# A change to a kernel

A Trainium2 kernel in Tile. Each change is traced through the code before it is run; then its result is given, and at the end why.

## The reference

~~~python
import jax, jax.numpy as jnp
from jax import lax
import numpy as np
D_MODEL = 1024
BATCH = 1
SEQ = 2048
DEPTH = 1
D_MIX = D_MODEL
D_CONV = D_MIX // 2
CONV_HEADS = 8
CONV_WIDTH = 3
D_POOL = D_MIX - D_CONV
POOL_WINDOWS = (2, 4, 8, 16)
N_POOL_GROUPS = len(POOL_WINDOWS)
D_POOL_GROUP = D_POOL // N_POOL_GROUPS
D_IN_PROJ = 3 * D_CONV + D_POOL
N_EXPERT_GROUPS = 4
EXPERTS_PER_GROUP = 8
N_EXPERTS = N_EXPERT_GROUPS * EXPERTS_PER_GROUP
TOP_K = 2
D_EXPERT = D_MODEL // 2
EXPERT_BLOCK = 128
D_PLE = 256
DEEPNORM_ALPHA = (2 * DEPTH) ** 0.25
DEEPNORM_BETA = (8 * DEPTH) ** -0.25
LN_EPS = 1e-5
kernel_name = "hybrid_conv_pool_hmoe_encoder"
def _layernorm(x, g, b):
    xf = x.astype(jnp.float32)
    mu = jnp.mean(xf, axis=-1, keepdims=True)
    var = jnp.mean(jnp.square(xf - mu), axis=-1, keepdims=True)
    y = (xf - mu) * lax.rsqrt(var + LN_EPS)
    return (y * g.astype(jnp.float32) + b.astype(jnp.float32)).astype(x.dtype)
def _centred_mean_minus_self(u, window):
    S = u.shape[1]
    left = window // 2
    right = window - 1 - left
    cs = jnp.cumsum(u, axis=1)
    cs0 = jnp.pad(cs, ((0, 0), (1, 0), (0, 0)))
    cs_ext = jnp.pad(cs0, ((0, 0), (left, right), (0, 0)), mode="edge")
    hi = cs_ext[:, window:window + S]
    lo = cs_ext[:, :S]
    t = jnp.arange(S)
    cnt = (jnp.minimum(t + right + 1, S) - jnp.maximum(t - left, 0)).astype(jnp.float32)
    return (hi - lo) / cnt[None, :, None] - u
def _hybrid_mixer(xn, w_in, b_in, conv_w, pool_w, pool_scale, w_o):
    B, S, _ = xn.shape
    z = xn @ w_in + b_in
    h = z[..., :D_CONV]
    gate_b = z[..., D_CONV:2 * D_CONV]
    gate_c = z[..., 2 * D_CONV:3 * D_CONV]
    u = z[..., 3 * D_CONV:]
    v = gate_c * h
    v = lax.conv_general_dilated(
        v, conv_w[:, None, :], window_strides=(1,), padding=((1, 1),),
        dimension_numbers=("NWC", "WIO", "NWC"), feature_group_count=D_CONV)
    y_conv = gate_b * v
    ug = u.astype(jnp.float32).reshape(B, S, N_POOL_GROUPS, D_POOL_GROUP)
    pooled = jnp.stack(
        [_centred_mean_minus_self(ug[:, :, g], w) for g, w in enumerate(POOL_WINDOWS)],
        axis=2).astype(xn.dtype)
    y_pool = jnp.einsum("bsgc,gcd->bsgd", pooled, pool_w).reshape(B, S, D_POOL) * pool_scale
    return jnp.concatenate([y_conv, y_pool], axis=-1) @ w_o
def _hierarchical_moe(xn, w_rg, b_rg, w_re, b_re, w1, w3, w2):
    B, S, D = xn.shape
    N = B * S
    xf = xn.reshape(N, D)
    x32 = xf.astype(jnp.float32)
    g_probs = jax.nn.softmax(x32 @ w_rg.astype(jnp.float32) + b_rg.astype(jnp.float32), axis=-1)
    g_sel = jnp.argmax(g_probs, axis=-1)
    g_w = jnp.take_along_axis(g_probs, g_sel[:, None], axis=1)[:, 0]
    e_logits = jnp.einsum("nd,gde->nge", x32, w_re.astype(jnp.float32)) + b_re.astype(jnp.float32)
    e_logits = jnp.take_along_axis(e_logits, g_sel[:, None, None], axis=1)[:, 0]
    top_val, top_idx = lax.top_k(e_logits, TOP_K)
    top_w = jax.nn.softmax(top_val, axis=-1) * g_w[:, None]
    expert_id = (g_sel[:, None] * EXPERTS_PER_GROUP + top_idx).reshape(-1).astype(jnp.int32)
    token_id = jnp.repeat(jnp.arange(N, dtype=jnp.int32), TOP_K)
    gate_w = top_w.reshape(-1)
    A = N * TOP_K
    n_slots = -(-(A + N_EXPERTS * (EXPERT_BLOCK - 1)) // EXPERT_BLOCK) * EXPERT_BLOCK
    n_blocks = n_slots // EXPERT_BLOCK
    order = jnp.argsort(expert_id)
    e_sorted = expert_id[order]
    counts = jnp.bincount(expert_id, length=N_EXPERTS).astype(jnp.int32)
    start = jnp.cumsum(counts) - counts
    padded = (counts + EXPERT_BLOCK - 1) // EXPERT_BLOCK * EXPERT_BLOCK
    padded_end = jnp.cumsum(padded)
    padded_start = padded_end - padded
    rank = jnp.arange(A, dtype=jnp.int32) - start[e_sorted]
    dest = padded_start[e_sorted] + rank
    slot_token = jnp.full((n_slots,), N, jnp.int32).at[dest].set(token_id[order])
    slot_w = jnp.zeros((n_slots,), jnp.float32).at[dest].set(gate_w[order])
    block_starts = jnp.arange(n_blocks, dtype=jnp.int32) * EXPERT_BLOCK
    block_expert = jnp.minimum(jnp.searchsorted(padded_end, block_starts, side="right"),
                               N_EXPERTS - 1).astype(jnp.int32)
    x_pad = jnp.concatenate([xf, jnp.zeros((1, D), xf.dtype)], axis=0)
    xs = x_pad[slot_token].reshape(n_blocks, EXPERT_BLOCK, D)
    def expert_block(args):
        xb, e = args
        hb = jax.nn.silu(xb @ w1[e]) * (xb @ w3[e])
        return hb @ w2[e]
    ys = lax.map(expert_block, (xs, block_expert)).reshape(n_slots, D)
    ys = ys * slot_w.astype(ys.dtype)[:, None]
    out = jax.ops.segment_sum(ys, slot_token, num_segments=N + 1)[:N]
    return out.reshape(B, S, D)
def setup_inputs(seed: int = 0) -> dict:
    key = jax.random.key(seed)
    ks = jax.random.split(key, 32)
    L, D = DEPTH, D_MODEL
    def nrm(k, shape, scale):
        return jax.random.normal(k, shape, jnp.float32) * scale
    return {
        "x": nrm(ks[0], (BATCH, SEQ, D), 1.0),
        "p": nrm(ks[1], (DEPTH, BATCH, SEQ, D_PLE), 1.0),
        "ln0_g": 1.0 + nrm(ks[2], (D,), 0.02),
        "ln0_b": nrm(ks[3], (D,), 0.02),
        "w_in": nrm(ks[4], (L, D, D_IN_PROJ), D ** -0.5),
        "b_in": nrm(ks[5], (L, D_IN_PROJ), 0.02),
        "conv_w": nrm(ks[6], (L, CONV_WIDTH, D_CONV), CONV_WIDTH ** -0.5),
        "pool_w": nrm(ks[7], (L, N_POOL_GROUPS, D_POOL_GROUP, D_POOL_GROUP), D_POOL_GROUP ** -0.5),
        "pool_scale": 1.0 + nrm(ks[8], (L, D_POOL), 0.02),
        "w_o": nrm(ks[9], (L, D_MIX, D), DEEPNORM_BETA * D_MIX ** -0.5),
        "ln1_g": 1.0 + nrm(ks[10], (L, D), 0.02),
        "ln1_b": nrm(ks[11], (L, D), 0.02),
        "w_router_group": nrm(ks[12], (L, D, N_EXPERT_GROUPS), D ** -0.5),
        "b_router_group": nrm(ks[13], (L, N_EXPERT_GROUPS), 0.01),
        "w_router_expert": nrm(ks[14], (L, N_EXPERT_GROUPS, D, EXPERTS_PER_GROUP), D ** -0.5),
        "b_router_expert": nrm(ks[15], (L, N_EXPERT_GROUPS, EXPERTS_PER_GROUP), 0.01),
        "w1": nrm(ks[16], (L, N_EXPERTS, D, D_EXPERT), D ** -0.5),
        "w3": nrm(ks[17], (L, N_EXPERTS, D, D_EXPERT), D ** -0.5),
        "w2": nrm(ks[18], (L, N_EXPERTS, D_EXPERT, D), DEEPNORM_BETA * D_EXPERT ** -0.5),
        "w_ple_gate": nrm(ks[19], (L, D, D), D ** -0.5),
        "b_ple_gate": nrm(ks[20], (L, D), 0.02),
        "w_ple_proj": nrm(ks[21], (L, D_PLE, D), DEEPNORM_BETA * D_PLE ** -0.5),
        "ln2_g": 1.0 + nrm(ks[22], (L, D), 0.02),
        "ln2_b": nrm(ks[23], (L, D), 0.02),
    }
def reference(x, p, ln0_g, ln0_b, w_in, b_in, conv_w, pool_w, pool_scale, w_o,
              ln1_g, ln1_b, w_router_group, b_router_group, w_router_expert,
              b_router_expert, w1, w3, w2, w_ple_gate, b_ple_gate, w_ple_proj,
              ln2_g, ln2_b):
    x = _layernorm(x, ln0_g, ln0_b)
    for i in range(DEPTH):
        mix = _hybrid_mixer(x, w_in[i], b_in[i], conv_w[i], pool_w[i], pool_scale[i], w_o[i])
        x = _layernorm(DEEPNORM_ALPHA * x + mix, ln1_g[i], ln1_b[i])
        ffn = _hierarchical_moe(x, w_router_group[i], b_router_group[i], w_router_expert[i],
                                b_router_expert[i], w1[i], w3[i], w2[i])
        ple = jax.nn.sigmoid(x @ w_ple_gate[i] + b_ple_gate[i]) * (p[i] @ w_ple_proj[i])
        x = _layernorm(DEEPNORM_ALPHA * x + ffn + ple, ln2_g[i], ln2_b[i])
    return x
_drawn_inputs = setup_inputs
def setup_inputs(seed=0):
    import zlib
    import numpy as np
    out = dict(_drawn_inputs(seed))
    spreads = {}
    factors = {'b_in': 14.907,
     'pool_scale': 16.711,
     'b_router_group': 26.774,
     'b_router_expert': 21.541,
     'b_ple_gate': 29.364,
     'ln2_g': 22.755,
     'ln2_b': 23.357,
     'ln0_b': 4.147}
    for name, (base, spread) in spreads.items():
        noise = np.random.default_rng([zlib.crc32(name.encode()), seed]).standard_normal(out[name].shape)
        drawn = base * np.exp(spread * noise) if base else spread * noise
        out[name] = __import__('jax').numpy.asarray(drawn.astype(out[name].dtype))
    for name, factor in factors.items():
        out[name] = (out[name] * factor).astype(out[name].dtype)
    return out
~~~

## The kernel

This version passes the check below. Parts that the changes do not touch are left out, as marked.

~~~python
from collections import deque
from contextlib import ExitStack
import concourse.bass as bass
import concourse.tile as tile
from concourse import mybir
from concourse._compat import with_exitstack
F32 = mybir.dt.float32
F32R = mybir.dt.float32r
BF = mybir.dt.bfloat16
I32 = mybir.dt.int32
AF = mybir.ActivationFunctionType
OP = mybir.AluOpType
AX = mybir.AxisListType
N = 2048
D = 1024
KD = D // 128
NT = N // 128
CH = 512
NCK = N // CH
EPS = 1e-5
ALPHA = 2.0 ** 0.25
NE = 32
NF, NR, NY = 26, 9, 12
NZ = 6
ZW = 544
CAPS = [320, 256] + [192] * 10 + [128] * 20
FULL = [c // 128 for c in CAPS]
HALF = [c % 128 // 64 for c in CAPS]
FCUM = [sum(FULL[:r]) for r in range(NE + 1)]
HCUM = [sum(HALF[:r]) for r in range(NE + 1)]
HROW = FCUM[NE] * 128
NB = FCUM[NE] + (HCUM[NE] + 1) // 2
def most_further_blocks():
    best = 0
    for m in range(1, NE + 1):
        need = [0] * m
        for r in range(m - 1, -1, -1):
            need[r] = max(CAPS[r] + 1, need[r + 1] if r + 1 < m else 0)
        left = 2 * N - sum(need)
        if left >= 0 and need[0] <= N:
            best = max(best, sum(-(-(need[r] - CAPS[r]) // 128) for r in range(m)) + left // 128 + m)
    return best
NOV = most_further_blocks()
def interleave(a, b):
    out = []
    for i, v in enumerate(a):
        out.append(v)
        out += b[i * len(b) // len(a):(i + 1) * len(b) // len(a)]
    return out
MANY = [r for r in range(NE) if CAPS[r] > 128]
ORDER = interleave(MANY, [r for r in range(NE) if CAPS[r] <= 128])
class Slots:
    def __init__(self, *parts):
        self.runs, n = [], 0
        for m in parts:
            self.runs.append((n, m))
            n += m
        self.age = {i: i - n for i in range(n)}
        self.clock = 0
        self.limit = 999
    def places(self, m, align, late):
        n = sum(n for _, n in self.runs)
        for first, size in self.runs:
            for i in range(first, first + size - m + 1, align):
                if (late or i + m <= self.limit) and all(i + j in self.age for j in range(m)):
                    packed = self.limit < n and m == 1 and i < self.limit
                    yield i < self.limit, -i if packed else max(self.age[i + j] for j in range(m)), i
    def get(self, m=1, align=1, late=False):
        best = min(self.places(m, align, late), default=None)
        assert best is not None, "no free slot"
        i = best[2]
        for j in range(m):
            del self.age[i + j]
        return i
    def has(self, m=1, align=1, late=False):
        return next(self.places(m, align, late), None) is not None
    def add(self, first, n):
        self.runs.append((first, n))
        for i in range(first, first + n):
            self.age[i] = self.clock
    def drop(self, first, n):
        self.runs.remove((first, n))
        for i in range(first, first + n):
            del self.age[i]
    def free(self, i, m=1):
        for j in range(m):
            assert i + j not in self.age
            self.clock += 1
            self.age[i + j] = self.clock
class Parts:
    def __init__(self):
        self.parts = []
    def add(self, view, first, n):
        self.parts.append((view, first, n))
    def __getitem__(self, key):
        p, q, *rest = key
        lo = q.start if isinstance(q, slice) else q
        for view, first, n in reversed(self.parts):
            if first <= lo < first + n:
                q = slice(lo - first, q.stop - first) if isinstance(q, slice) else lo - first
                return view[(p, q, *rest)]
        raise IndexError(lo)
class Background:
    def __init__(self):
        self.jobs = []
    def add(self, gen, rate=1.0):
        self.jobs.append([gen, rate, 0.0])
    def step(self):
        for job in list(self.jobs):
            job[2] += job[1]
            while job[2] >= 1.0:
                job[2] -= 1.0
                if next(job[0], DONE) is DONE:
                    self.jobs.remove(job)
                    break
    def forget(self, gen):
        self.jobs = [job for job in self.jobs if job[0] is not gen]
    def drain(self):
        while self.jobs:
            self.step()
DONE = object()
def wait(slots, m=1, align=1, keep=0, late=False):
    n = 0
    while len(slots.age) < m + keep or not slots.has(m, align, late):
        n += 1
        assert n < 10000, "no slot"
        yield
@with_exitstack
def hybrid_conv_pool_hmoe_encoder(ctx, tc, x, p, ln0_g, ln0_b, w_in, b_in, conv_w, pool_w, pool_scale,
# ... lines 130 to 132 left out
    consts = ctx.enter_context(tc.tile_pool(name="consts", bufs=1))
    psum = ctx.enter_context(tc.tile_pool(name="psum", bufs=1, space=bass.MemoryType.PSUM))
    FB, RB = Parts(), Parts()
    FB.add(consts.tile([128, NF, 1024], F32R, name="FB"), 0, NF)
    RB.add(consts.tile([128, NR, 1024], F32, name="RB"), 0, NR)
    region = tc.tile_pool(name="region", bufs=1)
    FB.add(region.__enter__().tile([128, NY, 1024], F32R, name="FY"), NF, NY)
    ZB = consts.tile([128, NZ, ZW], F32, name="ZB")
    PS = psum.tile([128, 8, 512], F32, name="PS")
    SF, SR, SZ, SP = Slots(NF, NY), Slots(NR), Slots(NZ), Slots(8)
    def dram(name, shape):
        return nc.dram_tensor(name, shape, F32, kind="Internal").ap()
# ... lines 145 to 147 left out
    yd = dram("yd", ((NB + NOV) * 128, D))
    def flat(ap, *shape):
        step, dims = 1, []
        for s in reversed(shape):
            dims.insert(0, [step, s])
            step *= s
        return bass.AP(tensor=ap.tensor, offset=ap.offset, ap=dims)
    xf, outf = flat(x, N, D), flat(out, N, D)
    win = flat(w_in, D, 2 * D)
    wof = flat(w_o, D, D)
    def mm3(o, ah, al, bh, bl, start, stop):
        nc.tensor.matmul(o, ah, bh, start=start, stop=False)
        nc.tensor.matmul(o, ah, bl, start=False, stop=False)
        nc.tensor.matmul(o, al, bh, start=False, stop=stop)
    def bcast(ap, n):
        return bass.AP(tensor=ap.tensor, offset=ap.offset, ap=[[0, 128], [1, n]])
    ident = consts.tile([128, 128], F32, name="ident")
# ... lines 165 to 168 left out
    nc.vector.tensor_scalar(ident, ioi, 0.0, None, op0=OP.is_equal)
    SZ.free(io)
    mhalf = consts.tile([128, 4], F32, name="mhalf")
    nc.gpsimd.memset(mhalf, -0.5)
    stats = consts.tile([128, 8, 12], F32, name="stats")
    mv = consts.tile([128, 8, 2], F32, name="mv")
    rstd = consts.tile([128, 8], F32, name="rstd")
    nbias = consts.tile([128, 8], F32, name="nbias")
    halo = consts.tile([128, 4, 19], F32, name="halo")
    colsT = consts.tile([128, 32], F32, name="colsT")
    inv = consts.tile([128, 4, 16], F32, name="inv")
# ... lines 180 to 188 left out
    def logits_wait():
        need("logits3")
        yield
    def run(gen):
        for _ in gen:
            bg.step()
    def ln_stats(v):
        s = turn[0] = (turn[0] + 1) % 8
        nc.vector.bn_stats(stats[:, s, 0:6], v[:, 0:512])
        nc.vector.bn_stats(stats[:, s, 6:12], v[:, 512:1024])
        nc.vector.bn_aggr(mv[:, s], stats[:, s])
        nc.gpsimd.tensor_scalar(rstd[:, s:s + 1], mv[:, s, 1:2], EPS, None, op0=OP.add)
        nc.gpsimd.tensor_tensor(rstd[:, s:s + 1], rstd[:, s:s + 1], mhalf[:, 0:1], op=OP.pow)
        return s
    def ln_apply(v, s, g, b):
        nc.vector.scalar_tensor_tensor(v, v, mv[:, s, 0:1], g, op0=OP.subtract, op1=OP.mult)
        nc.vector.scalar_tensor_tensor(v, v, rstd[:, s:s + 1], b, op0=OP.mult, op1=OP.add)
    def split(hi, lo, src, eng=nc.vector):
        nc.scalar.copy(hi, src)
        eng.tensor_sub(lo, src, hi)
    def transpose8(src):
        b = SP.get(2, 2)
        v = PS[:, b:b + 2].rearrange("p a (k t) -> p (a k) t", t=128)
        for k in range(KD):
            nc.tensor.transpose(v[:, k], src[:, k * 128:(k + 1) * 128], ident)
        return b, v
    gr0, br0 = SR.get(), SR.get()
    xin = {}
    def load_x(t):
        xin[t] = SR.get()
        nc.sync.dma_start(RB[:, xin[t]], xf[t * 128:(t + 1) * 128, :])
# ... lines 220 to 222 left out
        hi = SF.get(4)
        yield from wait(SF, 4)
        lo = SF.get(4)
# ... lines 226 to 228 left out
        def fin(t):
            q = t % 4
            nc.gpsimd.dma_start(x0d[t * 128:(t + 1) * 128, :], RB[:, xin[t]])
            yield from wait(SP, 2, 2)
            b, v = transpose8(RB[:, xin[t]])
            yield
            split(vh[:, :, q * 128:(q + 1) * 128], vl[:, :, q * 128:(q + 1) * 128], v)
            SP.free(b, 2)
            SR.free(xin.pop(t))
            yield
        ts = range(4 * c, 4 * c + 4)
# ... lines 240 to 276 left out
        last = c == 2 * s + 1
# ... lines 278 to 363 left out
        j, t0, n, ph, pl = pend.popleft()
# ... lines 365 to 404 left out
    def load_wo():
        for k in range(KD):
# ... lines 407 to 409 left out
            yield
            yield from wait(SF, late=True)
            hi = SF.get(late=True)
            yield from wait(SF, late=True)
            lo = SF.get(late=True)
            split(FB[:, hi], FB[:, lo], RB[:, r])
# ... lines 416 to 418 left out
    def after(n, gen):
        for _ in range(n):
            yield
        yield from gen
    zero_rows = list(range(HROW + HCUM[NE] * 64, (NB + NOV) * 128, 128))
    jobs = {}
    def start(name, gen, rate):
        jobs[name] = gen
        bg.add(gen, rate)
    def need(name):
        if name in jobs:
            gen = jobs.pop(name)
            n = 0
            while next(gen, DONE) is not DONE:
                n += 1
                if n > 40:
                    bg.step()
            bg.forget(gen)
# ... lines 437 to 490 left out
    brc = consts.tile([128, 1], F32, name="brc")
# ... lines 492 to 494 left out
    L = SR.get()
    LG = RB[:, L, :NT * 36].rearrange("p (t e) -> p t e", e=36)
    yT, xr = {}, {}
    def load_y(t):
# ... lines 499 to 506 left out
        yield
        yield from wait(SF, late=True)
        hi = SF.get(late=True)
        yield from wait(SF, late=True)
        lo = SF.get(late=True)
        split(FB[:, hi], FB[:, lo], RB[:, r])
# ... lines 513 to 516 left out
    def chunk_views(c):
        h, l = x1T[c]
        return [FB[:, q:q + 4].rearrange("p a (k t) -> p (a k) t", t=CH) for q in (h, l)]
# ... lines 520 to 538 left out
        while c not in x1T:
# ... lines 540 to 563 left out
    def router(c):
        vh, vl = chunk_views(c)
        b = SP.get()
        for k in range(KD):
            mm3(PS[:, b], wrhv[:, k], wrlv[:, k], vh[:, k], vl[:, k], k == 0, k == KD - 1)
            yield
        start(f"logits{c}", logits(c, b), 1.0)
# ... lines 571 to 584 left out
    def iota(name, shape, pattern, base=0, mult=0, dt=F32):
        v = consts.tile([128] + shape, dt, name=name)
        nc.gpsimd.iota(v, pattern=pattern, base=base, channel_multiplier=mult,
                       allow_small_or_imprecise_dtypes=True)
        return v
# ... lines 590 to 596 left out
    before = consts.tile([128, 128], BF, name="before")
    nc.vector.tensor_scalar(before, jpv, 0.0, None, op0=OP.is_gt)
    SZ.free(jp)
    ones = consts.tile([128, 128], BF, name="ones")
    nc.vector.memset(ones, 1.0)
    OH = consts.tile([128, 3, NT, NE], BF, name="OH")
    GW = consts.tile([128, 2, NT], F32, name="GW")
    SLF = consts.tile([128, 2, NT], F32, name="SLF")
    SLI = consts.tile([128, 2, NT], I32, name="SLI")
    BLK = consts.tile([128, 2, NT], F32, name="BLK")
    POS = consts.tile([128, 2, NT], F32, name="POS")
    TBI = consts.tile([128, NB], I32, name="TBI")
    TBH = consts.tile([64, NB - FCUM[NE]], I32, name="TBH")
    EOR = consts.tile([128, NE], I32, name="EOR")
    sm = RB[:, L, 576:736]
    e32 = RB[:, L, 576:896].rearrange("p (i e) -> p i e", e=NE)
    OEND = consts.tile([128, NE], F32, name="OEND")
    novi = consts.tile([128, 1], I32, name="novi")
    ctr = consts.tile([128, 1], F32, name="ctr")
    def first_max(dst, val, best, n):
        nc.vector.tensor_tensor(dst, val, best[:, :, None].to_broadcast([128, 4, n]), op=OP.is_ge)
        nc.vector.tensor_tensor(dst, dst, down[:, None, 8 - n:8].to_broadcast([128, 4, n]), op=OP.mult)
        nc.vector.tensor_reduce(best, dst, axis=AX.X, op=OP.max)
        nc.vector.tensor_tensor(dst, dst, best[:, :, None].to_broadcast([128, 4, n]), op=OP.is_equal)
    def expm(dst, tmp):
        nc.scalar.activation(dst, dst, AF.Tanh, scale=0.5)
        nc.vector.tensor_scalar(tmp, dst, -1.0, 1.0, op0=OP.mult, op1=OP.add)
        nc.vector.reciprocal(tmp, tmp)
        nc.vector.scalar_tensor_tensor(dst, dst, 1.0, tmp, op0=OP.add, op1=OP.mult)
    def route(c):
        T = slice(4 * c, 4 * c + 4)
# ... lines 628 to 655 left out
        nc.scalar.activation(d, d, AF.Tanh, scale=0.5)
# ... lines 657 to 666 left out
    def table(dst, rk, cum, shift, tmp):
        val = cum[shift:shift + NE]
        slope = [val[i + 1] - val[i] for i in range(NE - 1)]
        nc.vector.tensor_scalar(dst, rk, float(slope[0]), float(val[0]), op0=OP.mult, op1=OP.add)
        for i in range(1, NE - 1):
            if slope[i] != slope[i - 1]:
                nc.vector.tensor_scalar(tmp, rk, -float(i), 0.0, op0=OP.add, op1=OP.max)
                nc.vector.scalar_tensor_tensor(dst, tmp, float(slope[i] - slope[i - 1]), dst, op0=OP.mult, op1=OP.add)
    def dispatch():
        yield from wait(SP, 2, 2, keep=1)
        b0 = SP.get(2, 2)
        b1, b2 = SP.get(), b0 + 1
# ... lines 679 to 780 left out
        nc.vector.tensor_copy(TBH, PS[64:128, b2, FCUM[NE]:NB])
        SP.free(b2)
        yield
    w1f, w3f, w2f = flat(w1, NE, D, 512), flat(w3, NE, D, 512), flat(w2, NE, 512, D)
    wpg, wpp, pf = flat(w_pg, D, D), flat(w_pp, 256, D), flat(p, N, 256)
    wt = {}
    raws = deque()
    def expert_src(reg, i):
        if i < 8:
            f, k = (w1f, w3f)[i // 4], 2 * (i % 4)
            return f[bass.ds(reg, 1)][:, k * 128:(k + 2) * 128, :].rearrange("o (k p) f -> p (o k) f", p=128)
        return w2f[bass.ds(reg, 1)][:, (i - 8) * 128:(i - 7) * 128, :].rearrange("o p f -> p (o f)")
    def embed_src(i):
        h, q = divmod(i, 5)
        rows = wpg[2 * q * 128:(2 * q + 2) * 128] if q < 4 else wpp
        return rows[:, h * 512:(h + 1) * 512].rearrange("(k p) f -> p k f", p=128)
    def load_weights(items):
        regs = {}
        for kind, r, which in items:
            for i in which:
                while len(SR.age) <= rkeep[0] + rclaims[0] + (4 if (kind, r) == ("P", 3) else 0):
                    yield
                if kind == "A" and i == 0:
                    while not routed:
                        yield
                    regs[r] = nc.sync.value_load(EOR[0:1, r:r + 1], min_val=0, max_val=NE - 1)
                q = SR.get()
                nc.sync.dma_start(RB[:, q] if kind == "B" else RB[:, q].rearrange("p (k f) -> p k f", f=512),
                                  embed_src(i) if kind == "P" else expert_src(regs[r], i))
                raws.append((kind, r, i, q))
                yield
    def split_weights():
        while True:
            while not raws:
                yield
            while sum(i < SF.limit for i in SF.age) < 2 + claims[0]:
                yield
            while raws[0][:2] == ("P", 3) and not ended:
                yield
            kind, r, i, q = raws.popleft()
            hi, lo = SF.get(), SF.get()
            if kind == "P" and i % 5 == 4:
                nc.scalar.mul(FB[:, hi], RB[:, q], 0.5)
                nc.vector.scalar_tensor_tensor(FB[:, lo], RB[:, q], 0.5, FB[:, hi], op0=OP.mult, op1=OP.subtract)
            else:
                split(FB[:, hi], FB[:, lo], RB[:, q], nc.gpsimd if kind == "P" and r < 2 and i % 2 else nc.vector)
            SR.free(q)
            wt[kind, r, i] = (hi, lo)
            yield
    claims, rclaims = [0], [0]
    rkeep, routed, ended = [3], [], []
    def claimed(n):
        yield from wait(SF, keep=n - 1)
        claims[0] -= n
        return [SF.get() for _ in range(n)]
    def weight(kind, r):
        def get(i):
            n = 0
            while (kind, r, i) not in wt:
                bg.step()
                n += 1
                assert n < 10000, "weights"
            return wt.pop((kind, r, i))
        return get
    def take(slots, m=1, align=1):
        n = 0
        while not slots.has(m, align):
            bg.step()
            n += 1
            assert n < 10000, "no slot"
        return slots.get(m, align)
    based = dram("based", (N, D))
    base, xs, pT = {}, {}, {}
    def load_p(ts):
        n = 2 * len(ts)
        yield from wait(SR)
        r = SR.get()
        nc.sync.dma_start(RB[:, r, :n * 128].rearrange("p (q c) -> p q c", c=256),
                          pf[ts[0] * 128:(ts[-1] + 1) * 128, :].rearrange("(q p) c -> p q c", p=128))
        for _ in range(6):
            yield
        yield from wait(SP, 2, 2)
        b = SP.get(2, 2)
        v = PS[:, b:b + 2].rearrange("p a t -> p (a t)")[:, :n * 128]
        for k in range(n):
            nc.tensor.transpose(v[:, k * 128:(k + 1) * 128], RB[:, r, k * 128:(k + 1) * 128], ident)
        SR.free(r)
        yield
        hi, lo = yield from claimed(2)
        split(FB[:, hi, :n * 128], FB[:, lo, :n * 128], v)
        SP.free(b, 2)
        for i, t in enumerate(ts):
            pT[t] = (hi, lo, 2 * i, t == ts[-1])
        yield
    def load_x1(t, turned):
        yield from wait(SR)
        rclaims[0] -= 1
        base[t] = SR.get()
        nc.sync.dma_start(RB[:, base[t]], x1d[t * 128:(t + 1) * 128, :])
        for _ in range(6):
            yield
        if turned:
            yield from wait(SP, 2, 2)
            b, v = transpose8(RB[:, base[t]])
            yield
            xs[t] = yield from claimed(2)
            split(FB[:, xs[t][0]], FB[:, xs[t][1]], PS[:, b:b + 2].rearrange("p a t -> p (a t)"))
            SP.free(b, 2)
            yield
    def prepare(ts, turned):
        claims[0] += 2 * len(ts) * turned
        rclaims[0] += len(ts)
        for i in range(0, len(ts), 4):
            claims[0] += 2
            start(f"p{ts[i]}", load_p(ts[i:i + 4]), 1.0)
        start(f"x{ts[0]}", (v for t in ts for v in load_x1(t, turned)), 1.0)
    def lhs_chunk(t, k):
        c, q = divmod(t, 4)
        return [v[:, k, q * 128:(q + 1) * 128] for v in chunk_views(c)]
    def lhs_tile(t, k):
        return [FB[:, q, k * 128:(k + 1) * 128] for q in xs[t]]
    def embed(ts, lhs, w, done, halves=(0, 1)):
        for h in halves:
            cols = slice(h * 512, (h + 1) * 512)
            bs = {}
            for i in range(0, len(ts), 2):
                bs[ts[i]] = take(SP, 2, 2)
                bs[ts[i + 1]] = bs[ts[i]] + 1
            for i in range(4):
                wh, wl = w(5 * h + i)
                for j in range(2):
                    k = 2 * i + j
                    for t in ts:
                        mm3(PS[:, bs[t]], *lhs(t, k), FB[:, wh, j * 512:(j + 1) * 512],
                            FB[:, wl, j * 512:(j + 1) * 512], k == 0, k == KD - 1)
                        yield
                SF.free(wh)
                SF.free(wl)
            if h and ts[0] in xs:
                for t in ts:
                    for q in xs.pop(t):
                        SF.free(q)
            wh, wl = w(5 * h + 4)
            for i in range(0, len(ts), 4):
                need(f"p{ts[i]}")
            for t in ts:
                z = take(SZ)
                v = ZB[:, z, :512]
                nc.vector.tensor_add(v, PS[:, bs[t]], RB[:, bp, cols])
                SP.free(bs[t])
                nc.scalar.activation(v, v, AF.Tanh, scale=0.5)
                b = take(SP)
                ph, pl, o, last = pT[t]
                for k in range(2):
                    c = slice((o + k) * 128, (o + k + 1) * 128)
                    mm3(PS[:, b], FB[:, ph, c], FB[:, pl, c], FB[:, wh, k * 512:(k + 1) * 512],
                        FB[:, wl, k * 512:(k + 1) * 512], k == 0, k == 1)
                    yield
                nc.vector.scalar_tensor_tensor(v, v, 1.0, PS[:, b], op0=OP.add, op1=OP.mult)
                SP.free(b)
                need(f"x{ts[0]}")
                a = RB[:, base[t], cols]
                nc.vector.scalar_tensor_tensor(a, a, ALPHA, v, op0=OP.mult, op1=OP.add)
                SZ.free(z)
                if h:
                    pT.pop(t)
                    if last:
                        SF.free(ph)
                        SF.free(pl)
                    done(t)
            SF.free(wh)
            SF.free(wl)
    def base_done(t):
        nc.gpsimd.dma_start(based[t * 128:(t + 1) * 128, :], RB[:, base[t]])
        SR.free(base.pop(t))
    for name in ("y0", "y1"):
        start(name, load_y(int(name[1:])), 1.0)
    PRE, MID, END = ([10, 11], [12, 13, 14, 15]), [6, 7, 8, 9], [0, 1, 2, 3, 4, 5]
    items = [("P", 0, range(10)), ("P", 1, range(10))]
    for i, r in enumerate(ORDER):
        items.append(("A", r, range(8)))
        if i:
            items.append(("B", ORDER[i - 1], range(8, 12)))
        if i == NE // 2 - 1:
            items.append(("P", 2, range(5)))
        if i == NE // 2:
            items.append(("P", 2, range(5, 10)))
    items += [("B", ORDER[-1], range(8, 12)), ("P", 3, range(10))]
    groups = [[t] for t in range(NT - 2)] + [[NT - 2, NT - 1]]
    for ts in groups:
        for t in ts:
            need(f"y{t}")
        for t in range(ts[-1] + 1, min(NT, ts[-1] + 3)):
            if t not in yT and f"y{t}" not in jobs:
# ... lines 975 to 990 left out
    SF.limit = 999
    region.__exit__(None, None, None)
    late = ctx.enter_context(tc.tile_pool(name="late", bufs=1))
    RB.add(late.tile([128, NY, 1024], F32, name="RY"), NR, NY)
    SR.add(NR, NY)
    bp = SR.get()
# ... lines 997 to 1010 left out
    def last_route():
        yield from logits_wait()
        yield from route(3)
        yield from dispatch()
        SR.free(L)
# ... lines 1016 to 1027 left out
    def gather(n, idx, half):
# ... lines 1029 to 1032 left out
        nc.gpsimd.indirect_dma_start(out=v, out_offset=None, in_=x1d,
                                     in_offset=bass.IndirectOffsetOnAxis(ap=idx, axis=0))
# ... lines 1035 to 1057 left out
        yield
    def product(o, xs, k, wh, wl, start, stop):
        c = slice(k * 128, (k + 1) * 128)
        if len(xs) == 2:
            mm3(o, xs[0][:, c], xs[1][:, c], wh, wl, start, stop)
        else:
            nc.tensor.matmul(o, xs[0][:, c], wh, start=start, stop=False)
            nc.tensor.matmul(o, xs[0][:, c], wl, start=False, stop=stop)
    def stage1(ns, w):
        xs = {n: [FB[:, q] for q in xg[n]] for n in ns}
# ... lines 1068 to 1134 left out
        ws = {}
# ... lines 1136 to 1173 left out
    def start_gather(i):
        if i < NE:
            for m in members[ORDER[i]]:
                claims[0] += 1 if blocks[m][2] else 2
                start(f"g{m}", gather(m, blocks[m][0], blocks[m][2]), 1.0)
    def second(r):
        def dst(n):
            row = blocks[n][1]
            return yd[row:row + (64 if blocks[n][2] else 128), :]
        return stage2(members[r], weight("B", r), dst)
    claims[0] -= first
    start_gather(0)
    for i, r in enumerate(ORDER):
        for m in members[r]:
            need(f"g{m}")
        start_gather(i + 1)
        run(stage1(members[r], weight("A", r)))
        if i:
            run(second(ORDER[i - 1]))
        if i == NE // 2 - 2:
            prepare(MID, True)
        if i == NE // 2 - 1:
            need(f"x{MID[0]}")
            w = weight("P", 2)
            run(embed(MID, lhs_tile, w, base_done, (0,)))
        if i == NE // 2:
            run(embed(MID, lhs_tile, w, base_done, (1,)))
        if i == NE - 1:
            prepare(END, True)
    rkeep[0] = 4
    run(second(ORDER[-1]))
    load, cut = jobs.pop("load"), jobs.pop("split")
    bg.forget(load)
    bg.forget(cut)
    bg.drain()
    g2, b2 = SR.get(), SR.get()
    nc.scalar.dma_start(RB[:, g2], bcast(ln2_g, D))
    nc.scalar.dma_start(RB[:, b2], bcast(ln2_b, D))
    nov_n = nc.values_load(novi[0:1, 0:1], min_val=0, max_val=NOV)
    nc.vector.memset(ctr, 0.0)
    with tc.For_i(0, nov_n, 1) as it:
        z, zm = SZ.get(), SZ.get()
        at = ZB[:, zm, 0:2 * NT].rearrange("p (i t) -> p i t", t=NT)
        nc.vector.tensor_scalar(ZB[:, zm, 40:41], ctr, float(NB), None, op0=OP.add)
        nc.vector.tensor_scalar(at, BLK, ZB[:, zm, 40:41], None, op0=OP.is_equal)
        nc.vector.tensor_tensor(at, at, tok[:, None, :].to_broadcast([128, 2, NT]), op=OP.mult)
        b = SP.get()
        for q in range(2 * NT):
            i, t = divmod(q, NT)
            v = ZB[:, z, (q % 4) * 128:(q % 4) * 128 + 128]
            nc.vector.tensor_scalar(v, io, POS[:, i, t:t + 1], None, op0=OP.is_equal)
            nc.tensor.matmul(PS[:, b, 0:1], v, at[:, i, t:t + 1], start=q == 0, stop=q == 2 * NT - 1)
        idx = ZB[:, zm, 42:43].bitcast(I32)
        nc.vector.tensor_copy(idx, PS[:, b, 0:1])
# ... lines 1228 to 1234 left out
        def further(i):
            q = SR.get()
            dst = RB[:, q].rearrange("p (k f) -> p k f", f=512) if i < 8 else RB[:, q]
            nc.sync.dma_start(dst, expert_src(reg, i))
            hi, lo = SF.get(), SF.get()
            split(FB[:, hi], FB[:, lo], RB[:, q])
            SR.free(q)
            return hi, lo
        claims[0] += 2
        for _ in gather("o", idx, False):
            pass
        SZ.free(z)
        SZ.free(zm)
        for _ in stage1(["o"], further):
            pass
        for _ in stage2(["o"], further, lambda n: yd[bass.ds((it + NB) * 128, 128)]):
            pass
    start("load", load, 1.0)
    start("split", cut, 1.0)
    ended.append(True)
    claims[0] += 6
    rkeep[0] = 4
    yq = {}
    def fetch(ts):
        for t in ts:
            if t not in base:
                yield from wait(SR)
                base[t] = SR.get()
                nc.sync.dma_start(RB[:, base[t]], based[t * 128:(t + 1) * 128, :])
            for i in range(2):
                while not len(SR.age) > 1 and not (claims[0] and SF.has()):
                    yield
                pool, buf = (SR, RB) if len(SR.age) > 1 else (SF, FB)
                q = pool.get()
                claims[0] -= pool is SF
                y = buf[:, q] if pool is SR else buf[:, q].bitcast(F32)
                yq[t, i] = (pool, q, y)
                nc.gpsimd.indirect_dma_start(out=y, out_offset=None, in_=yd,
                                             in_offset=bass.IndirectOffsetOnAxis(ap=SLI[:, i, t:t + 1], axis=0))
                yield
            start(f"f{t}", finish(t), 1.0)
    def finish(t):
        for _ in range(6):
            yield
        while t in END and t not in embedded:
            yield
        a = RB[:, base[t]]
        s = turn[0] = (turn[0] + 1) % 8
        for i in range(2):
            pool, q, y = yq.pop((t, i))
            nc.vector.scalar_tensor_tensor(a, y, GW[:, i, t:t + 1], a, op0=OP.mult,
                                           op1=OP.add, **({"accum_out": nbias[:, s:s + 1]} if i else {}))
            pool.free(q)
            claims[0] += pool is SF
            yield
        nc.gpsimd.tensor_scalar(nbias[:, s:s + 1], nbias[:, s:s + 1], -1.0 / D, None, op0=OP.mult)
        yield from wait(SP, 2, 2)
        b = SP.get(2, 2)
        nc.scalar.activation(PS[:, b:b + 2].rearrange("p a t -> p (a t)"), a, AF.Square, bias=nbias[:, s:s + 1],
                             accum_out=rstd[:, s:s + 1])
        SP.free(b, 2)
        nc.gpsimd.tensor_scalar(rstd[:, s:s + 1], rstd[:, s:s + 1], 1.0 / D, EPS, op0=OP.mult, op1=OP.add)
        nc.gpsimd.tensor_tensor(rstd[:, s:s + 1], rstd[:, s:s + 1], mhalf[:, 0:1], op=OP.pow)
        nc.gpsimd.tensor_tensor(nbias[:, s:s + 1], nbias[:, s:s + 1], rstd[:, s:s + 1], op=OP.mult)
        yield
        nc.scalar.activation(a, a, AF.Identity, bias=nbias[:, s:s + 1], scale=rstd[:, s:s + 1])
        nc.vector.tensor_mul(a, a, RB[:, g2])
        nc.gpsimd.tensor_add(a, a, RB[:, b2])
        nc.sync.dma_start(outf[t * 128:(t + 1) * 128, :], a)
        SR.free(base.pop(t))
        yield
    embedded = []
    start("y", fetch([t for t in range(NT) if t not in END] + END), 1.0)
    run(embed(END, lhs_tile, weight("P", 3), embedded.append))
    bg.forget(jobs.pop("split"))
    bg.drain()
_INS = ["x", "p", "ln0_g", "ln0_b", "w_in", "b_in", "conv_w", "pool_w", "pool_scale", "w_o", "ln1_g", "ln1_b",
        "w_router_group", "b_router_group", "w_router_expert", "b_router_expert", "w1", "w3", "w2",
        "w_ple_gate", "b_ple_gate", "w_ple_proj", "ln2_g", "ln2_b"]
_OUTS = [((1, 2048, 1024), "float32")]
def build(nc, arrays):
    args = []
    for name in _INS:
        a = arrays[f"in_{name}_dram"]
        args.append(nc.dram_tensor(f"in_{name}_dram", a.shape, mybir.dt.from_np(a.dtype), kind="ExternalInput").ap())
    for i, (shape, dtype) in enumerate(_OUTS):
        args.append(nc.dram_tensor(f"out_{i}_dram", shape, F32, kind="ExternalOutput").ap())
    with tile.TileContext(nc) as tc:
        hybrid_conv_pool_hmoe_encoder(tc, *args)
def kernel(**inputs):
    import numpy as np
    import concourse.bacc as bacc
    from concourse.bass_utils import run_bass_kernel_spmd
    nc = bacc.Bacc("TRN2", target_bir_lowering=False, num_devices=1)
    arrays = {f"in_{n}_dram": np.ascontiguousarray(inputs[n]) for n in _INS}
    build(nc, arrays)
    r = run_bass_kernel_spmd(nc, [arrays], core_ids=[0])
    return r.results[0]["out_0_dram"]
~~~

## The check

Each version is built for the chip and then run in the instruction-level simulator with its race detector on. The run must end, and the outputs must be finite and agree with the reference within bounds. A version can fail by a data race, a semaphore race, a deadlock, NaN or inf, wrong values, a read of memory that it has not written, or a refusal by the build. The simulator fills memory that was never written with NaN and refuses most reads of bytes that still belong to an earlier tile. Tile gives a tile its slot at its first write; tiles of one tag take their slots in the order in which the code first writes them, while other ready work may be reordered; a deadlock over slots is found when the kernel is built.

## Change 1, to the kernel above

~~~diff
--- before.py
+++ after.py
@@ -798,7 +798,7 @@
         regs = {}
         for kind, r, which in items:
             for i in which:
-                while len(SR.age) <= rkeep[0] + rclaims[0] + (4 if (kind, r) == ("P", 3) else 0):
+                while len(SR.age) <= rkeep[0] + rclaims[0]:
                     yield
                 if kind == "A" and i == 0:
                     while not routed:
@@ -815,8 +815,6 @@
                 yield
             while sum(i < SF.limit for i in SF.age) < 2 + claims[0]:
                 yield
-            while raws[0][:2] == ("P", 3) and not ended:
-                yield
             kind, r, i, q = raws.popleft()
             hi, lo = SF.get(), SF.get()
             if kind == "P" and i % 5 == 4:
@@ -828,7 +826,7 @@
             wt[kind, r, i] = (hi, lo)
             yield
     claims, rclaims = [0], [0]
-    rkeep, routed, ended = [3], [], []
+    rkeep, routed = [3], []
     def claimed(n):
         yield from wait(SF, keep=n - 1)
         claims[0] -= n
@@ -852,25 +850,23 @@
     based = dram("based", (N, D))
     base, xs, pT = {}, {}, {}
     def load_p(ts):
-        n = 2 * len(ts)
         yield from wait(SR)
         r = SR.get()
-        nc.sync.dma_start(RB[:, r, :n * 128].rearrange("p (q c) -> p q c", c=256),
-                          pf[ts[0] * 128:(ts[-1] + 1) * 128, :].rearrange("(q p) c -> p q c", p=128))
+        nc.sync.dma_start(RB[:, r, :512].rearrange("p (q c) -> p q c", c=256),
+                          pf[ts[0] * 128:(ts[1] + 1) * 128, :].rearrange("(q p) c -> p q c", p=128))
         for _ in range(6):
             yield
-        yield from wait(SP, 2, 2)
-        b = SP.get(2, 2)
-        v = PS[:, b:b + 2].rearrange("p a t -> p (a t)")[:, :n * 128]
-        for k in range(n):
-            nc.tensor.transpose(v[:, k * 128:(k + 1) * 128], RB[:, r, k * 128:(k + 1) * 128], ident)
+        yield from wait(SP)
+        b = SP.get()
+        for k in range(4):
+            nc.tensor.transpose(PS[:, b, k * 128:(k + 1) * 128], RB[:, r, k * 128:(k + 1) * 128], ident)
         SR.free(r)
         yield
-        hi, lo = yield from claimed(2)
-        split(FB[:, hi, :n * 128], FB[:, lo, :n * 128], v)
-        SP.free(b, 2)
+        q, = yield from claimed(1)
+        split(FB[:, q, :512], FB[:, q, 512:], PS[:, b])
+        SP.free(b)
         for i, t in enumerate(ts):
-            pT[t] = (hi, lo, 2 * i, t == ts[-1])
+            pT[t] = (q, 2 * i)
         yield
     def load_x1(t, turned):
         yield from wait(SR)
@@ -888,11 +884,11 @@
             SP.free(b, 2)
             yield
     def prepare(ts, turned):
+        for i in range(0, len(ts), 2):
+            claims[0] += 1
+            start(f"p{ts[i]}", load_p(ts[i:i + 2]), 1.0)
         claims[0] += 2 * len(ts) * turned
         rclaims[0] += len(ts)
-        for i in range(0, len(ts), 4):
-            claims[0] += 2
-            start(f"p{ts[i]}", load_p(ts[i:i + 4]), 1.0)
         start(f"x{ts[0]}", (v for t in ts for v in load_x1(t, turned)), 1.0)
     def lhs_chunk(t, k):
         c, q = divmod(t, 4)
@@ -921,21 +917,15 @@
                     for q in xs.pop(t):
                         SF.free(q)
             wh, wl = w(5 * h + 4)
-            for i in range(0, len(ts), 4):
-                need(f"p{ts[i]}")
             for t in ts:
                 z = take(SZ)
                 v = ZB[:, z, :512]
                 nc.vector.tensor_add(v, PS[:, bs[t]], RB[:, bp, cols])
                 SP.free(bs[t])
                 nc.scalar.activation(v, v, AF.Tanh, scale=0.5)
+                need(f"p{t}")
                 b = take(SP)
-                ph, pl, o, last = pT[t]
-                for k in range(2):
-                    c = slice((o + k) * 128, (o + k + 1) * 128)
-                    mm3(PS[:, b], FB[:, ph, c], FB[:, pl, c], FB[:, wh, k * 512:(k + 1) * 512],
-                        FB[:, wl, k * 512:(k + 1) * 512], k == 0, k == 1)
-                    yield
+                yield from embed_product(t, PS[:, b], wh, wl)
                 nc.vector.scalar_tensor_tensor(v, v, 1.0, PS[:, b], op0=OP.add, op1=OP.mult)
                 SP.free(b)
                 need(f"x{ts[0]}")
@@ -943,13 +933,47 @@
                 nc.vector.scalar_tensor_tensor(a, a, ALPHA, v, op0=OP.mult, op1=OP.add)
                 SZ.free(z)
                 if h:
-                    pT.pop(t)
-                    if last:
-                        SF.free(ph)
-                        SF.free(pl)
+                    release_p(t)
                     done(t)
             SF.free(wh)
             SF.free(wl)
+    def embed_product(t, o, wh, wl):
+        q, i = pT[t]
+        for k in range(2):
+            c = (i + k) * 128
+            mm3(o, FB[:, q, c:c + 128], FB[:, q, 512 + c:640 + c], FB[:, wh, k * 512:(k + 1) * 512],
+                FB[:, wl, k * 512:(k + 1) * 512], k == 0, k == 1)
+            yield
+    def release_p(t):
+        q, i = pT.pop(t)
+        if i:
+            SF.free(q)
+    def embed_tile(t, ws):
+        need(f"x{t}")
+        b = take(SP, 2, 2)
+        for k in range(KD):
+            for h in range(2):
+                wh, wl = (FB[:, q, k % 2 * 512:(k % 2 + 1) * 512] for q in ws[5 * h + k // 2])
+                mm3(PS[:, b + h], *lhs_tile(t, k), wh, wl, k == 0, k == KD - 1)
+                yield
+        for q in xs.pop(t):
+            SF.free(q)
+        need(f"p{t}")
+        for h in range(2):
+            cols = slice(h * 512, (h + 1) * 512)
+            z = take(SZ)
+            v = ZB[:, z, :512]
+            nc.vector.tensor_add(v, PS[:, b + h], RB[:, bp, cols])
+            SP.free(b + h)
+            nc.scalar.activation(v, v, AF.Tanh, scale=0.5)
+            m = take(SP)
+            yield from embed_product(t, PS[:, m], *ws[5 * h + 4])
+            nc.vector.scalar_tensor_tensor(v, v, 1.0, PS[:, m], op0=OP.add, op1=OP.mult)
+            SP.free(m)
+            a = RB[:, base[t], cols]
+            nc.vector.scalar_tensor_tensor(a, a, ALPHA, v, op0=OP.mult, op1=OP.add)
+            SZ.free(z)
+        release_p(t)
     def base_done(t):
         nc.gpsimd.dma_start(based[t * 128:(t + 1) * 128, :], RB[:, base[t]])
         SR.free(base.pop(t))
@@ -1198,14 +1222,14 @@
             run(embed(MID, lhs_tile, w, base_done, (0,)))
         if i == NE // 2:
             run(embed(MID, lhs_tile, w, base_done, (1,)))
-        if i == NE - 1:
-            prepare(END, True)
     rkeep[0] = 4
+    claims[0] += 7
     run(second(ORDER[-1]))
     load, cut = jobs.pop("load"), jobs.pop("split")
     bg.forget(load)
     bg.forget(cut)
     bg.drain()
+    claims[0] -= 7
     g2, b2 = SR.get(), SR.get()
     nc.scalar.dma_start(RB[:, g2], bcast(ln2_g, D))
     nc.scalar.dma_start(RB[:, b2], bcast(ln2_b, D))
@@ -1251,9 +1275,6 @@
             pass
     start("load", load, 1.0)
     start("split", cut, 1.0)
-    ended.append(True)
-    claims[0] += 6
-    rkeep[0] = 4
     yq = {}
     def fetch(ts):
         for t in ts:
@@ -1262,14 +1283,9 @@
                 base[t] = SR.get()
                 nc.sync.dma_start(RB[:, base[t]], based[t * 128:(t + 1) * 128, :])
             for i in range(2):
-                while not len(SR.age) > 1 and not (claims[0] and SF.has()):
-                    yield
-                pool, buf = (SR, RB) if len(SR.age) > 1 else (SF, FB)
-                q = pool.get()
-                claims[0] -= pool is SF
-                y = buf[:, q] if pool is SR else buf[:, q].bitcast(F32)
-                yq[t, i] = (pool, q, y)
-                nc.gpsimd.indirect_dma_start(out=y, out_offset=None, in_=yd,
+                yield from wait(SR)
+                yq[t, i] = SR.get()
+                nc.gpsimd.indirect_dma_start(out=RB[:, yq[t, i]], out_offset=None, in_=yd,
                                              in_offset=bass.IndirectOffsetOnAxis(ap=SLI[:, i, t:t + 1], axis=0))
                 yield
             start(f"f{t}", finish(t), 1.0)
@@ -1281,31 +1297,47 @@
         a = RB[:, base[t]]
         s = turn[0] = (turn[0] + 1) % 8
         for i in range(2):
-            pool, q, y = yq.pop((t, i))
-            nc.vector.scalar_tensor_tensor(a, y, GW[:, i, t:t + 1], a, op0=OP.mult,
+            nc.vector.scalar_tensor_tensor(a, RB[:, yq[t, i]], GW[:, i, t:t + 1], a, op0=OP.mult,
                                            op1=OP.add, **({"accum_out": nbias[:, s:s + 1]} if i else {}))
-            pool.free(q)
-            claims[0] += pool is SF
+            if i == 0:
+                SR.free(yq.pop((t, 0)))
             yield
         nc.gpsimd.tensor_scalar(nbias[:, s:s + 1], nbias[:, s:s + 1], -1.0 / D, None, op0=OP.mult)
-        yield from wait(SP, 2, 2)
-        b = SP.get(2, 2)
-        nc.scalar.activation(PS[:, b:b + 2].rearrange("p a t -> p (a t)"), a, AF.Square, bias=nbias[:, s:s + 1],
-                             accum_out=rstd[:, s:s + 1])
-        SP.free(b, 2)
+        q = yq.pop((t, 1))
+        nc.scalar.activation(RB[:, q], a, AF.Square, bias=nbias[:, s:s + 1], accum_out=rstd[:, s:s + 1])
+        SR.free(q)
         nc.gpsimd.tensor_scalar(rstd[:, s:s + 1], rstd[:, s:s + 1], 1.0 / D, EPS, op0=OP.mult, op1=OP.add)
         nc.gpsimd.tensor_tensor(rstd[:, s:s + 1], rstd[:, s:s + 1], mhalf[:, 0:1], op=OP.pow)
         nc.gpsimd.tensor_tensor(nbias[:, s:s + 1], nbias[:, s:s + 1], rstd[:, s:s + 1], op=OP.mult)
         yield
         nc.scalar.activation(a, a, AF.Identity, bias=nbias[:, s:s + 1], scale=rstd[:, s:s + 1])
         nc.vector.tensor_mul(a, a, RB[:, g2])
-        nc.gpsimd.tensor_add(a, a, RB[:, b2])
+        (nc.gpsimd if t % 2 else nc.vector).tensor_add(a, a, RB[:, b2])
         nc.sync.dma_start(outf[t * 128:(t + 1) * 128, :], a)
         SR.free(base.pop(t))
         yield
     embedded = []
-    start("y", fetch([t for t in range(NT) if t not in END] + END), 1.0)
-    run(embed(END, lhs_tile, weight("P", 3), embedded.append))
+    rest = [t for t in range(NT) if t not in END]
+    tail = [v for n, t in enumerate(END) for v in rest[(2 * n + 1 if n else 0):2 * n + 3] + [t]]
+    tail += [t for t in rest if t not in tail]
+    start("y", fetch(tail), 1.0)
+    def prepare_tile(i):
+        if i < len(END):
+            t = END[i]
+            if i % 2 == 0:
+                claims[0] += 1
+                start(f"p{t}", load_p(END[i:i + 2]), 1.0)
+            claims[0] += 2
+            rclaims[0] += 1
+            start(f"x{t}", load_x1(t, True), 1.0)
+    prepare_tile(0)
+    w = weight("P", 3)
+    ws = [w(i) for i in range(10)]
+    prepare_tile(1)
+    for i, t in enumerate(END):
+        run(embed_tile(t, ws))
+        embedded.append(t)
+        prepare_tile(i + 2)
     bg.forget(jobs.pop("split"))
     bg.drain()
 _INS = ["x", "p", "ln0_g", "ln0_b", "w_in", "b_in", "conv_w", "pool_w", "pool_scale", "w_o", "ln1_g", "ln1_b",
~~~

### Trace

1. Hunks, in order.
- `load_weights`: the extra margin of 4 SR slots before `("P", 3)` goes.
- `split_weights`: the stop until `ended` goes, so P3 halves enter SF before the `For_i`; the list `ended` goes.
- `load_p`: two tiles per job, one PSUM bank, one SF slot (hi in columns 0:512, lo in 512:1024).
- `prepare`: one claim per pair of tiles.
- `embed`: `need(f"p{t}")` per tile, then `embed_product` and `release_p`.
- New `embed_product`, `release_p`, `embed_tile`.
- `prepare(END, True)` goes; `claims[0] += 7` stands around the last `second`, later `-= 7`.
- After the loop `ended.append`, `claims[0] += 6` and a repeated `rkeep[0] = 4` go.
- `fetch`: SR only. `finish`: `Square` writes the SR slot of the second gathered row instead of PSUM; the last add alternates engines.
- Tail: a new fetch order, `prepare_tile`, ten P3 pairs held in `ws`, six `embed_tile` runs.

2. `load_p` shapes. The DMA view is `RB[:, r, :512]` as (2, 256), with source rows `ts[0]*128:(ts[1]+1)*128`, 256 rows of 256. Four transposes of 128 columns fill one 512-column fp32 bank. `split` writes FB columns 0:512 and 512:1024, all 1024 of the slot. In `embed_product`, i = 0 gives c = 0, 128 and i = 2 gives c = 256, 384; lo is 512+c to 640+c, at most 1024. Every byte read was written by the same `split`.

3. Does `release_p` free the pair slot too early? `if i: SF.free(q)` fires for the tile with i = 2, the second one. PRE, MID and END groups have 2, 4, 4 and 6 tiles, all even and processed in order. The free follows that tile's last use.

4. SF room across the `For_i`. SF has 26 slots once the region is gone. Before `claims[0] += 7`, P3 is split only after all four pairs of the last B, which hold 8 slots, and with hidden data still resident. That leaves room for at most 8 P3 pairs. During the last `second`, a split needs 9 free and leaves 7 or more. Eight pairs plus one more gives 18 used and 8 free. In the loop `gather` claims 2, and each `further` takes 2 with no wait. `stage1`, `stage2` and `hidden` are left out, so their peak cannot be formed; the change reserves 7 for it.

5. SR room before the loop: 9 + 12 = 21. `bp` and at most 10 P3 raws leave about 10, and `g2`, `b2` take two more. `further` takes one and frees it. No shortage shows.

6. SF at the tail. `ws` holds 20, leaving 6. `prepare_tile(0)` claims 3 and `prepare_tile(1)` claims 2. With nine pairs split, free minus claims is 8 - 3 = 5, above the 2 needed for the last pair. `ws` completes in a few background steps, called k below.

7. PSUM at the tail. `embed_tile` holds two banks, then one for the product; `load_x1` takes a pair and `load_p` one. Eight banks cover this, and `need` or `take` runs the jobs meanwhile. The groups on `b` and `b + 1` interleave but sit in different banks. The Trainium skill's PSUM page makes the region that a first matmul clears its own bank, so neither clears the other.

8. `finish`. `nc.scalar.activation(RB[:, q], a, AF.Square, ...)` overwrites row 1 after the vector op that reads it; both are traced accesses to one tile, so Tile orders them. ScalarE writing fp32 to SBUF is legal. The add of `b2` on VectorE is ordinary.

9. Who gives `base[t]` for END tiles? `fetch` still has `if t not in base:` followed by a DMA from `based[t * 128:(t + 1) * 128, :]`. `based` is written only by `base_done`, which the printed calls pass for MID; PRE is the other early group. END tiles get `embedded.append` instead, so rows of tiles 0 to 5 have no printed writer. The new code must therefore run `load_x1(t)` before `fetch` reaches t. Before the change, `prepare(END, True)` started all six loads before the last `second`, and END came last in the fetch order.

10. The new order. `rest` is 6..15, so `tail` = 6, 7, 8, 0, 9, 10, 1, 11, 12, 2, 13, 14, 3, 15, 4, 5. Each tile costs `fetch` two yields. Tile 0 is met on call 7; `x0` set `base[0]` in step 1. Tile 1 is met on call 13; `prepare_tile(1)` comes after about k steps, so `base[1]` is set for small k. Tile 2 is met on call 19.

11. When is `base[2]` set? `prepare_tile(2)` runs after `run(embed_tile(0, ws))`. That generator yields 16 times for the gate matmuls and 2 for each of two products, 20 in all, with one `bg.step()` each. `need("x0")` adds none for up to 40 tries. So `x2` first runs in step k + 21, later than step 19.

12. Could SR shortage hold `fetch` back? With `bp`, `g2`, `b2` held, 18 slots remain. A `finish` started in step s frees its first row at s+7, its second at s+9, its base at s+10. In step 12, tiles 6, 7, 8, 0, 9, 10 and `base[1]` hold 2+3+3+3+3+3+1 = 18, which just fits. In step 17, tiles 8, 0, 1, 9, 10, 11, 12 hold 1+3+3+3+3+3+2 = 18, again a fit. After step 18, tile 9 has freed a row and 17 are used. In step 19 one slot is free, `2 not in base` holds, and the DMA from `based[256:384]` is issued.

13. Sensitivity. One hidden SR holder shifts this by a step or two. About three would be needed to push tile 2 past step k + 21. No printed line shows such holders, though lines near `bp` are left out.

14. Do the bytes reach the output? `load_x1(2)` later sets `base[2] = SR.get()` unconditionally, so the slot filled from unwritten DRAM is dropped and leaked, and `finish(2)` waits for `embedded`. The values would come out right; the fault is the read itself. The leak of up to four slots does not stop progress: finished `rest` tiles and tile 0 return theirs.

15. Weighing. Shapes, claims and PSUM use close. The remaining fault is the DMA of rows of `based` that nothing wrote, reached in step 19 against k + 21. It rests on 18 free SR slots and on the simulator objecting to a copy whose result is unused. If that copy is tolerated the outputs should agree. The forecast is a read of unwritten memory, with substantial doubt.

Verdict before the run: it reads memory that it has not written, or goes out of bounds (chance of passing: 46 in 100).

### Result

The version produced NaN or inf.

~~~text
NonfiniteError: based has 131072 nan elements, 100%
~~~

## Trying a fix

Steps 9 to 12 found this. The 131072 elements are 128 rows of 1024, exactly one tile's copy out of `based`, and 100% NaN fits rows that no `base_done` wrote. The repair makes `fetch` wait for `load_x1` to supply an END tile's `base`.

~~~diff
--- before.py
+++ after.py
@@ -1279,4 +1279,6 @@
     def fetch(ts):
         for t in ts:
+            while t in END and t not in base:
+                yield
             if t not in base:
                 yield from wait(SR)
~~~

`fetch` now copies from `based` only for tiles outside END, and no base slot is overwritten or leaked. While it waits it holds no slot for the coming tile; `embed_tile` and `prepare_tile` advance without it, so no cycle shows. At most a few END tiles hold three SR slots each out of about 18. The remaining risk is a value or slot fault later in the rewritten tail, which the first failure would have hidden. Chance of passing: 88 in 100.

The patched version passed the check.

The pass confirms that the faulty read was the copy from `based` and the check found no second fault behind it; the patched version was not run on a chip. The patch cures the fault and keeps the change. It gives up some overlap: the gathers from `yd` of a waiting tile, and of the tiles behind it in `tail`, wait too, though they need no `base`. So a wait in `fetch` was not the only possible repair: skipping the copy for tiles in END would also remove the read, since `finish` waits for `embedded` and by then `load_x1` has set `base`. No other printed place needs the same mend.

## Why change 1 failed

The rule is in the check: a version fails if it reads memory that it has not written, and the rows of a DRAM tensor are such memory.

In the passing kernel the same test, `if t not in base:`, stood. It was protected because `prepare(END, True)` started, before the last `second`, one job that runs all six `load_x1` loads, and `bg.drain()` finished that job before `fetch` began.

On a chip the stale row would be discarded; by the code only the checker objects (not run).

The trace in hindsight. The real cause was reached before the run, and steps 9 to 12 decided it. The failing result settles step 15's doubt: the checker does object to the copy itself, and since the simulator fills unwritten memory with NaN it names the fault by the NaN in `based`. It does not settle which tile was read, nor step 14's claim that the outputs would have come out right with that read in place (not run). The patched version's pass bears out that the shapes, claims and PSUM use close. Step 4, step 13 and the size of k rest on left-out lines or estimates.

To carry over. When a change starts loads later or reorders a consumer that falls back to DRAM on `not in` a dictionary, count which comes first for each key; where the consumer can come first, check that the fallback's rows have been written by then.
